# A change to a kernel

A Trainium2 kernel in raw Bass. Each change is traced through the code before it is run; then its result is given, and at the end why.

## The inputs

From the reference program:

~~~python
D_MODEL = 1024
BATCH = 1
SEQ = 512
DEPTH = 2
CTX_LEN = 256
GRID_W = 64
EPS = 1e-6
ROPE_BASE = 10000.0
Q_BLOCK = 128
f32 = jnp.float32
H_A = 4
DH_A = 64
DV_A = 2 * DH_A
A_W = H_A * DV_A
H_B = 4
DH_B = 128
B_W = H_B * DH_B
GDN_CHUNK = 64
CONV_K = 5
H_C = 8
DH_C = 128
WIN_R = 8
WIN_C = 16
MIX_ODD = H_C * DH_C
MIX_EVEN = A_W + B_W
EVEN_IN = 3 * A_W + 4 * B_W + 4 * H_B
EVEN_CUTS = [A_W, 2 * A_W, 3 * A_W, 3 * A_W + 3 * B_W, 3 * A_W + 4 * B_W]
FF_HIDDEN = ((8 * D_MODEL // 3 + 255) // 256) * 256
N_EVEN = (DEPTH + 1) // 2
N_ODD = DEPTH // 2
N_MIXERS = 3
PLE_DIM = 256
D_FF = 4 * D_MODEL
RMS_EPS = 1e-6
SC_WIDTH = 3
ATTN_HEAD_DIM = 128
ATTN_HEADS_PER_GROUP = D_MODEL // ATTN_HEAD_DIM
DILATED_PATTERNS = ((128, 1), (512, 4), (2048, 16))
N_ATTN_GROUPS = len(DILATED_PATTERNS)
ROPE_THETA = 500000.0
ROPE_DIM = ATTN_HEAD_DIM // 4
D_RNN = 1280
N_LRU_BLOCKS = 10
LRU_BLOCK = D_RNN // N_LRU_BLOCKS
LRU_CONV_WIDTH = 4
LRU_C = 8.0
_drawn_inputs = setup_inputs
def setup_inputs(seed=0):
    out = dict(first_inputs(seed))
    for name, value in second_inputs(seed + 1).items():
        if name != "x":
            out[name + "_2"] = value
    return out
def setup_inputs(seed=0):
    import zlib
    import numpy as np
    out = dict(_drawn_inputs(seed))
    spreads = {}
    factors = {'norm_mix': 7.424,
     'norm_ffn': 4.554,
     'diff_qk_gain': 8.0,
     'diff_lambda': 8.0,
     'diff_subln': 52.936,
     'gdn_norm': 8.0,
     'na_qk_gain': 8.0,
     'na_rpb': 64.0,
     'norm_ple_2': 200.0,
     'norm_mix_2': 7.492,
     'norm_mlp_2': 33.485,
     'p_2': 8.0,
     'attn_w_qkv_2': 3.185,
     'attn_w_o_2': 3.198,
     'ple_w_gate_2': 8.0,
     'ple_w_proj_2': 8.0}
    for name, (base, spread) in spreads.items():
        noise = np.random.default_rng([zlib.crc32(name.encode()), seed]).standard_normal(out[name].shape)
        drawn = base * np.exp(spread * noise) if base else spread * noise
        out[name] = __import__('jax').numpy.asarray(drawn.astype(out[name].dtype))
    for name, factor in factors.items():
        out[name] = (out[name] * factor).astype(out[name].dtype)
    return out
~~~

## The kernel

This version passes the check below. Parts that the changes do not touch are left out, as marked.

~~~python
from contextlib import ExitStack
import numpy as np
import concourse.bass as bass
from concourse import mybir
P = 128
D = 1024
KD = D // P
LAT, CTX = 512, 256
T = LAT + CTX
NT = T // P
HD = 128
FF = 2816
KF = FF // P
MLP = 4096
KM = MLP // P
GRID = 64
H_EVEN, H_ODD = 4, 8
EVEN_V, EVEN_B, EVEN_GATES = 1024, 1536, 3584
CONV, SCONV = 5, 3
OPS_STEPS = 9
LEVELS = 7
# ... lines 22 to 27 stand in the diff
LAM_INIT = 0.2
NRES = 4
RPB_R, RPB_C = 15, 31
RPB_PAD = 64
BW = 14 * GRID
F32 = mybir.dt.float32
I32 = mybir.dt.int32
ALU = mybir.AluOpType
ACT = mybir.ActivationFunctionType
AX = mybir.AxisListType.X
ds = bass.ds
def shape_constants():
    c = {}
    p = np.arange(P)
    c["ident"] = np.eye(P)
    c["ones"] = np.ones((P, P))
    c["sel32"] = (p[:, None] % 32 == np.arange(34)[None]) * 1.0
    c["half"] = (p[:, None] // 64 == p[None, :] // 64) * 1.0
    r = np.zeros((P, P))
    e = np.arange(0, P, 2)
    r[e + 1, e] = -1.0
    r[e, e + 1] = 1.0
    c["rotA"] = r
    c["upto"] = np.stack([p[:, None] <= p[None, :], p[:, None] >= p[None, :]], 1) * 1.0
    cols = np.arange(GRID)
    start = np.clip(cols - 8, 0, GRID - 16)
    ok = (cols[None] >= start[:, None]) & (cols[None] < start[:, None] + 16)
    c["near"] = np.tile(np.where(ok, 0.0, -BIGM), (2, 1))
    x = np.add.outer(np.arange(2 * NRES - 1) - 3, NRES * p).ravel()[None]
    ok = (x <= 4 * p[:, None]) & (x >= 4 * p[:, None] - 128)
    c["band"] = np.where(ok, 0.0, -BIGM)
    ok4 = p[None, :] <= p[:, None]
    ok16 = ok4 & ((p[:, None] - p[None, :]) % 4 == 0)
    c["dil"] = np.concatenate([np.where(ok4, 0.0, -BIGM), np.where(ok16, 0.0, -BIGM)], 1)
    inv = np.float32(10000.0) ** (-np.arange(16, dtype=np.float32) / np.float32(16))
    t = np.arange(LAT)
    row, col = (t // GRID).astype(np.float32), (t % GRID).astype(np.float32)
    ang = np.concatenate([row[:, None] * inv, col[:, None] * inv], 1)
    idx = (p % 64) // 2
    c["cosA"] = np.cos(ang)[:, idx].T
    c["sinA"] = np.sin(ang)[:, idx].T
    lev = []
    for b in range(LAST):
        w = 1 << b
        same = p[:, None] // (2 * w) == p[None, :] // (2 * w)
        low = same & (p[:, None] // w % 2 == 1) & (p[None, :] // w % 2 == 0)
        lev.append(np.stack([low.T, low], 1))
    c["levels"] = np.stack(lev, 1).reshape(P, LAST * 2 * P)
    invp = np.zeros((P, 1), np.float32)
    f = np.float32(500000.0) ** (np.float32(-2.0) * np.arange(16, dtype=np.float32) / np.float32(32))
    invp[:16, 0] = f
    invp[32:48, 0] = -f
    c["invp"] = invp
    return {k: np.ascontiguousarray(v.reshape(P, -1), np.float32) for k, v in c.items()}
def offsets(parts):
    at, out = 0, {}
    for name, width in parts:
        out[name] = (at, at + width)
        at += width
    return out, at
CONST_PARTS = [("ident", P), ("ones", P), ("sel32", 34), ("half", P), ("rotA", P), ("upto", 2 * P),
               ("near", GRID), ("dil", 2 * P), ("cosA", LAT), ("sinA", LAT),
               ("levels", LAST * 2 * P), ("invp", 1)]
COL_PARTS = [("norm_mix", 2 * KD), ("norm_ffn", 2 * KD), ("ada_b", 2 * 48), ("c", 2 * KD),
             ("diff_gain", 2), ("subln", 1), ("conv", CONV * 12), ("gdn_norm", 1), ("na_gain", 2),
             ("norm_mix_2", 2 * KD), ("norm_mlp_2", 2 * KD), ("norm_ple_2", 2 * KD),
             ("norm_final_2", KD), ("sconv", SCONV * KD)]
CONST_AT, CONST_N = offsets(CONST_PARTS)
COL_AT, COL_N = offsets(COL_PARTS)
CONST_FIRST = CONST_AT["half"][0]
MOD_FIRST, MOD_STEPS = 16, 5
LINEAR = [("even_qk", 2, 4), ("even_v", 1, 3), ("even_b", 4, 8),
          ("even_out", 2, 4), ("up0", 11, 0), ("down0", 6, 0), ("odd_v", 1, 6),
          ("near_qk", H_ODD // 2, 0), ("odd_out", 2, 4), ("up1", 11, 0), ("down1", 6, 0), ("sc_in", 6, 0),
          ("sc_out", 2, 4), ("mup0", 8, 0), ("mdown0", 8, 0), ("ple0", 2, 0), ("dil", 16, 8),
          ("dil_out", 2, 4), ("mup1", 8, 0), ("mdown1", 8, 0), ("ple1", 2, 0)]
FILLS, BUFS, _f, _b = {}, {}, 0, 0
for _name, _nf, _nb in LINEAR:
    FILLS[_name], BUFS[_name] = _f, _b
    _f, _b = _f + _nf, _b + _nb
# ... lines 108 to 128 left out
def views(nc, ctx):
# ... lines 130 to 138 left out
    psl = ctx.enter_context(nc.psum_tensor("ps_lin", [P, 2, 1024], F32))
# ... lines 140 to 157 left out
    m["levels"] = cut(const, CONST_AT["levels"][0], LAST, 2, P).bitcast(mybir.dt.uint32)
# ... lines 159 to 186 left out
    m["gL"], m["gX"], m["gY"] = (cut(h, i * 1536, 12, P) for i in range(3))
    m["gq"], m["gk"], m["gv"] = ([cut(t, i * T, T) for t in (x, big)] for i in range(3))
    m["kt"], m["gS"] = cut(big, 2304, NT, P), cut(big, 3072, 12, P)
# ... lines 190 to 226 left out
    for name, width in (("down0", T), ("down1", LAT)):
        m["DOWN"][name] = (m["HID"], width, m["STR"]["up" + name[-1]],
# ... lines 229 to 284 left out
def network(nc, a):
    with ExitStack() as ctx:
# ... lines 287 to 293 left out
        CYB, YCYB = ([v[:, u:u + 512] for u in (0, 512)] for v in (psl[:, 0, :], psl[:, 1, :]))
# ... lines 295 to 309 left out
        def _(sp):
# ... lines 311 to 419 left out
            def up_phase(l, prev):
                w = a["ffn_w_in"][l]
                strassen_fills(f"up{l}", prev,
# ... lines 423 to 543 left out
        def _(pe):
# ... lines 545 to 801 left out
            with pe.Fori(0, H_EVEN) as h:
# ... lines 803 to 815 left out
                def scores(i):
# ... lines 817 to 821 left out
                    for mp in range(2):
                        if i:
                            pe.wait_ge(s.d_exp, 12 * h + 2 * (i - 1) + mp + 1)
                        r = slice(64 * mp, 64 * mp + 64)
# ... lines 826 to 830 left out
                def turn(i):
# ... lines 832 to 835 left out
                    for b in range(0 if i < 4 else 4, NT):
                        c = slice(b * P, (b + 1) * P)
                        mm(psc[:, c], PR[z][:, c], m["DG"][:, z, :], start=True, stop=False)
                        last = mm(psc[:, c], PR[z + 1][:, c], m["DG"][:, z + 1, :], start=False, stop=True)
                    last.then_inc(s.d_turn, 1)
                scores(0)
                mod_slot(h, 1)
                for i in range(NT):
                    if i + 1 < NT:
                        scores(i + 1)
                    if i in (2, 4):
                        mod_slot(h, i // 2 + 1)
                    turn(i)
                pe.wait_ge(s.d_pt, 6 * h + 6)
                pe.wait_ge(s.d_v, h + 1)
                steps(psl[:, 0, 0:LAT], [(m["VH"][:, b, :], PT[:, b, 0:LAT]) for b in range(NT)])
                steps(psl[:, 0, LAT:T], [(m["VH"][:, 4 + b, :], m["PTC"][:, b, :]) for b in range(2)])\
                    .then_inc(s.d_pv, 1)
                def out_squares():
                    pe.wait_ge(s.d_osq, h + 1)
                    for u, v in parts(T):
                        last = mm(psc[:, u:v], ones, m["SQ"][:, 0, u:v], start=True, stop=True)
                    last.then_inc(s.d_oms, 1)
                later(h, 1, 1, between=out_squares)
                mod_slot(h, 4)
                pe.wait_ge(s.o_new, h + 1)
                later(h, 1, 0)
                mod_slot(h, 5)
            pe.wait_ge(s.mod_new, H_EVEN)
            gL, gX, gY, gS = (m[k] for k in ("gL", "gX", "gY", "gS"))
            for q in range(2):
                pe.wait_ge(buf_free[q], BUFS["even_out"])
            def over_tokens(places, rows):
                for ps, u, v in places:
                    last = mm(ps, ones, rows[:, u:v], start=True, stop=True)
                return last
            def delta_decay(n, d, places):
                pe.wait_ge(s.r_rb, 2 * n + d + 1)
                over_tokens(places, m["gD"][:, d * NT:(d + 1) * NT, :].rearrange("p a b -> p (a b)"))\
                    .then_inc(s.r_grow, 1)
            def delta_sums(n, j, places):
                pe.wait_ge(s.r_sq, 2 * n + j + 1)
                over_tokens(places, m["SQ"][:, j, :]).then_inc(s.r_ss, 1)
            def delta_out_sums(h, places):
                pe.wait_ge(s.r_osq, h + 1)
                over_tokens(places, m["SQ"][:, 0, :]).then_inc(s.r_oms, 1)
            def delta_head(h):
                gq, gk, gv, qg = (m[k][h % 2] for k in ("gq", "gk", "gv", "qg"))
                n = h + 1 if h + 1 < H_EVEN else None
                pe.wait_ge(s.r_norm, 2 * h + 2)
                if h:
                    pe.wait_ge(s.r_u_out, 12 * h)
                for t in range(NT):
                    c = slice(t * P, (t + 1) * P)
                    last = mm(psc[:, c], gk[:, c], gk[:, c], start=True, stop=True)
                last.then_inc(s.r_kk, 1)
                pe.wait_ge(s.r_diff, 2 * h + 2)
                pe.wait_ge(s.r_qe, 2 * h + 2)
                pe.wait_ge(s.r_conv, h + 1)
                if h:
                    pe.wait_ge(s.r_state, 12 * h)
                    pe.wait_ge(s.r_o, 12 * h)
                for t in range(NT):
                    last = pe.transpose(psl[:, 0, t * P:(t + 1) * P], gv[:, t * P:(t + 1) * P], ident)
                last.then_inc(s.r_vt, 1)
                if h:
                    delta_out_sums(h - 1, SIDE)
                for t in range(NT):
                    last = pe.transpose(psl[:, 1, t * P:(t + 1) * P], gk[:, t * P:(t + 1) * P], ident)
                last.then_inc(s.r_kt, 1)
                if h:
                    pe.wait_ge(s.r_oln, h)
                for t in range(NT):
                    c = slice(t * P, (t + 1) * P)
                    last = mm(psd[:, c], gk[:, c], gq[:, c], start=True, stop=True)
                last.then_inc(s.r_kq, 1)
                def products(e, g):
                    c = 3 * (e - 1) + g
                    if e == 1:
                        pe.wait_ge(s.r_l, 2 * h + (1 if g == 0 else 2))
                    pe.wait_ge(s.r_y, R_Y * h + (min(g + 1, 2) if e == 1 else 2 + c - 2))
                    if c >= 2:
                        pe.wait_ge(s.r_cy_out, R_CY * h + c - 1)
                    else:
# ... lines 920 to 926 stand in the diff
                    pe.wait_ge(s.r_cy_out, R_CY * h + c + 1)
                    pe.wait_ge(s.r_x, R_X * h + (min(g + 1, 2) if e == 1 else 2 + c - 2))
                    if c >= 2:
                        pe.wait_ge(s.r_y, R_Y * h + 2 + c - 1)
                    else:
# ... lines 932 to 966 stand in the diff
                    for g in range(3):
                        updates(e, g)
                    if n is not None and e == 2:
                        pe.wait_ge(s.r_kq_out, 2 * h + 2)
                        delta_sums(n, 0, SIDE)
                    if n is not None and e == 3:
                        pe.wait_ge(s.r_ln, 2 * n + 1)
                        delta_sums(n, 1, SIDE)
                    if n is not None and e == 4:
                        pe.wait_ge(s.r_ln, 2 * n + 2)
                        delta_decay(n, 0, SIDE)
                    if n is not None and e == 5:
                        pe.wait_ge(s.r_qe, 2 * n + 1)
                        delta_decay(n, 1, SIDE)
                for d in range(2):
                    pe.wait_ge(s.r_ops, OPS_STEPS * h + 4 + d)
                    pe.wait_ge(s.r_corner, 2 * h + d + 1)
                    for t in range(NT):
                        j = d * NT + t
                        last = mm(psl[:, d, t * P:(t + 1) * P], m["nwT"][:, j, :], gY[:, j, :], start=True, stop=True)
                    last.then_inc(s.r_w, 1)
                pe.wait_ge(s.r_ops, OPS_STEPS * (h + 1))
                pe.wait_ge(s.r_aqk, 2 * h + 2)
                for i in range(NT):
                    n = 12 * h + 2 * i
                    for d in range(2):
                        j = d * NT + TILES[d][i]
                        at = slice(d * 512, d * 512 + P)
                        if i == 0:
                            pe.wait_ge(s.r_w_out, 2 * h + d + 1)
                        else:
                            pe.wait_ge(s.r_state, n + d - 1)
                        last = mm(psc[:, at], gY[:, j, :], m["bv"][:, j, :], start=True, stop=(i == 0))
                        if i:
                            last = mm(psc[:, at], m["nwT"][:, j, :], m["gst"][:, d, :], start=False, stop=True)
                        last.then_inc(s.r_u, 1)
                    for d in range(2):
                        j = d * NT + TILES[d][i]
                        at = slice(d * 512, d * 512 + P)
                        pe.wait_ge(s.r_u_out, n + d + 1)
                        if i:
                            pe.wait_ge(s.r_o, n + d - 1)
                            mm(psl[:, d, 512:512 + P], m["gst"][:, d, :], qg[:, j, :], start=True, stop=False)
                        mm(psl[:, d, 512:512 + P], m["gu"][:, d, :], m["aqk"][:, j, :], start=(i == 0), stop=True)\
                            .then_inc(s.r_oT, 1)
                        mm(psl[:, d, 0:P], m["kg"][:, j, :], m["gu"][:, d, :], start=True, stop=True)\
                            .then_inc(s.r_kv, 1)
            for d in range(2):
                delta_decay(0, d, DECAY0[d])
            for j in range(2):
                delta_sums(0, j, SUMS0[j])
            for h in range(H_EVEN):
                delta_head(h)
            pe.wait_ge(s.r_u_out, 12 * H_EVEN)
            pe.wait_ge(s.r_state, 12 * H_EVEN)
            pe.wait_ge(s.r_o, 12 * H_EVEN)
            pe.wait_ge(s.o_new, 2 * H_EVEN - 1)
            begun("even_out", 0, 0, 2, T)
            delta_out_sums(H_EVEN - 1, whole(psc))
            begun("even_out", 0, 2, KD - 1, T)
            pe.wait_ge(s.o_new, 2 * H_EVEN)
            cols_phase("even_out", 2, T, O, ahead=1)
            square_sum("ffn0", T)
            strassen("up0", T, "ffn0")
            pe.wait_ge(s.up_new, KF)
            down_phase("down0")
            square_sum("mix1", T)
            values(BUFS["odd_v"], m["WV"], FILLS["odd_v"], norm_of="mix1")
            pe.wait_ge(s.v1_in, 32)
            values(BUFS["odd_v"] + 3, m["WV1"], width=2 * P)
            NPT, SB = m["NPT"], m["SB"]
            def raw_q(h, out):
                pe.wait_ge(ring_full[h % 2], 32 * (FILLS["near_qk"] + h // 2 + 1))
                steps(out, [(WC[h % 2][:, k, 0:P], H[:, k, 0:LAT]) for k in range(KD)]).then_inc(s.a_lin, 1)
            def raw_k(h, k0, k1):
                for k in range(k0, k1):
                    for u, v in parts(T):
                        last = mm(psd[:, u:v], WC[h % 2][:, k, P:2 * P], H[:, k, u:v], start=(k == 0), stop=(k == KD - 1))
                if k1 == KD:
                    last.then_inc(s.a_lin, 1)
# ... lines 1047 to 1165 left out
            def dil_scores(h, i):
# ... lines 1167 to 1169 left out
                r = slice(i * P, (i + 1) * P)
# ... lines 1171 to 1194 left out
            def dil_head(h, before):
                def slot(g):
                    n, e = base + 4 * h + g, ev + 4 * h + g
                    raw, ws, first = WC[g % 2], weights[g % 2], before is None and g == 0
                    def four(out, lhs, rhs, ready):
                        if g == 3:
                            for t in range(2):
                                c = slice(t * P, (t + 1) * P)
# ... lines 1203 to 1252 left out
                def v_tiles(par):
                    for t in (2 * par, 2 * par + 1):
                        tok = slice(t * P, (t + 1) * P)
# ... lines 1256 to 1301 left out
        def _(act):
# ... lines 1303 to 1440 left out
            gS, gD = m["gS"], m["gD"]
# ... lines 1442 to 1491 left out
            def delta_head(h):
# ... lines 1493 to 1504 left out
                for e in range(1, LEVELS):
                    for g in range(3 if e < LAST else 2):
                        c = 3 * (e - 1) + g
                        act.wait_ge(s.r_cy, R_CY * h + c + 1)
                        if e < LAST:
                            fn(four(gS, g), tiles(CYB[c % 2]), ACT.Copy).then_inc(s.r_cy_out, 1)
                        else:
                            lo, up = CORNER[g]
                            fn(half(gS, g)[up, :, lo], corners(CYB[c % 2][up, :]), ACT.Copy).then_inc(s.r_cy_out, 1)
                    if e == LAST:
                        for d in range(2):
                            lo, up = CORNER[d]
                            c = 3 * (LAST - 1) + d
                            act.wait_ge(s.r_ycy, R_CY * h + c + 1)
                            fn(half(m["gY"], d)[up, :, lo], corners(YCYB[c % 2][up, :]), ACT.Copy).then_inc(s.r_corner, 1)
# ... lines 1520 to 1596 left out
            def swiglu(l, width):
                _, _, ev, _ = STRASSEN[f"up{l}"]
# ... lines 1599 to 1601 left out
                strassen(f"up{l}", width, gate)
# ... lines 1603 to 1753 left out
            def dil_head(h, before):
# ... lines 1755 to 1764 left out
                for t in range(2):
                    c = slice(t * P, (t + 1) * P)
# ... lines 1767 to 1780 left out
        def _(dve):
# ... lines 1782 to 2105 left out
            def differences(n, d, places):
                dve.wait_ge(s.r_gh, n + 1)
                dve.wait_ge(s.r_grow, 2 * n + d + 1)
                for ps, u, v in places:
                    c = slice(d * NT + u // P, d * NT + v // P)
# ... lines 2111 to 2123 left out
            def delta_head(h):
                n = h + 1 if h + 1 < H_EVEN else None
                bh, gv = m["bh"][h % 2], m["gv"][h % 2]
                for d in range(2):
                    dve.wait_ge(s.r_kk, h + 1)
                    dve.wait_ge(s.r_decay, 2 * h + d + 1)
                    chain(tt(half(m["gL"], d), tiles(psc[:, 0:T]), half(gD, d), mul))
                    stt(half(m["gL"], d), half(m["gL"], d), -1.0, over_cols(bh[:, d * NT:(d + 1) * NT]), mul, mul)\
# ... lines 2132 to 2134 left out
                    dve.copy_predicated(half(m["gX"], d), over_tiles(m["levels"][:, 0, 1 - d, :]), half(m["gL"], d))\
                        .then_inc(s.r_x, 1)
                    dve.wait_ge(s.r_x, R_X * h + d + 1)
                    dve.transpose(half(m["gY"], d), half(m["gX"], d)).then_inc(s.r_y, 1)
# ... lines 2139 to 2141 left out
                for e in range(1, LEVELS):
                    if n is not None and e >= 5:
                        differences(n, e - 5, SIDE)
                    if 1 < e < LAST:
                        for g in range(3):
                            dve.wait_ge(s.r_y, R_Y * h + 2 + 3 * (e - 2) + g + 1)
                            dve.transpose(four(m["gX"], g), four(m["gY"], g)).then_inc(s.r_x, 1)
                    for g in range(3 if e < LAST else 0):
                        c = 3 * (e - 1) + g
                        dve.wait_ge(s.r_ycy, R_CY * h + c + 1)
                        dve.copy_predicated(by_pair(four(m["gY"], g)), level(e, g), by_pair(tiles(YCYB[c % 2])))\
                            .then_inc(s.r_y, 1)
                    if e == LAST - 1:
                        for d in range(2):
                            a, b = QUARTER[d]
                            dve.wait_ge(s.r_y, R_Y * h + 2 + 3 * (LAST - 1) - 1 + d)
                            dve.transpose(half(m["gX"], d)[b, :, a], half(m["gY"], d)[a, :, b]).then_inc(s.r_x, 1)
# ... lines 2159 to 2214 left out
            def swiglu(l, width):
                _, _, ev, _ = STRASSEN[f"up{l}"]
# ... lines 2217 to 2221 left out
                strassen(f"up{l}", width, lambda i, sl: (SQ[:, sl, 0:width], RS[:, sl, 0:width]), post,
# ... lines 2223 to 2490 left out
        def _(pool):
# ... lines 2492 to 2539 left out
            def eye(h):
                for d in range(2):
                    if h:
                        pool.wait_ge(s.r_ycy, R_CY * h - 1 + d)
                    else:
                        pool.wait_ge(s.r_kk, 1)
                    pool.tensor_copy(half(m["gX"], d), over_tiles(ident)).then_inc(s.r_eye, 1)
# ... lines 2547 to 2555 left out
            def decay_rows(n, h):
# ... lines 2557 to 2560 left out
                for d in range(2):
                    c = slice(d * NT, (d + 1) * NT)
# ... lines 2563 to 2688 left out
~~~

## The check

Each version is built for the chip and then run in the instruction-level simulator with its race detector on. The run must end, and the outputs must be finite and agree with the reference within bounds. A version can fail by a data race, a semaphore race, a deadlock, NaN or inf, wrong values, a read of memory that it has not written, or a refusal by the build. The simulator fills memory that was never written with NaN and refuses most reads of bytes that still belong to an earlier tile. The race detector takes semaphore waits and drains, with what follows from them, as order. Queue order serves between TensorE's matmuls and transposes, except in the row-tile case below; on another engine it does not order a compute instruction's write after an earlier compute instruction's read, whatever the distance. It also counts as data races, when nothing orders them, two engines on one PSUM bank and 32-partition quadrant, reads included; two matmuls from different row tiles of one tiling mode into one bank and quadrant; and two Pool instructions in which different Q7 cores both read or both write the same 16 partitions, the cores being counted from each operand's start partition. A wait on an engine's compute instruction covers its earlier compute instructions. Most reads of SBUF or PSUM bytes last written under another tensor's name are refused, padding included.

## Change 1, to the kernel above

~~~diff
--- before.py
+++ after.py
@@ -22,6 +22,7 @@
 LAST = LEVELS - 1
 R_CY, R_X, R_Y = 3 * (LAST - 1) + 2, 2 + 3 * (LAST - 2) + 2, 2 + 3 * (LAST - 1)
 QUARTER = [(slice(0, 32), slice(32, 64)), (slice(96, 128), slice(64, 96))]
+HALVES = [slice(0, 64), slice(64, 128)]
 CORNER = [(slice(64, 128), slice(0, 64)), (slice(0, 64), slice(64, 128))]
 BIGM = 1.0e30
 LN_EPS = 1e-6
@@ -920,7 +921,9 @@
                         pe.wait_ge(s.r_vt_out, h + 1)
                     for i in range(4):
                         j = 4 * g + i
-                        last = mm(CYB[c % 2][:, i * P:(i + 1) * P], gL[:, j, :], gY[:, j, :], start=True, stop=True)
+                        for r in HALVES if h or e > 1 else [slice(0, P)]:
+                            last = mm(CYB[c % 2][r, i * P + r.start:i * P + r.stop], gL[r, j, r], gY[r, j, r],
+                                      start=True, stop=True)
                     last.then_inc(s.r_cy, 1)
                 def updates(e, g):
                     c = 3 * (e - 1) + g
@@ -932,35 +935,39 @@
                         pe.wait_ge(s.r_kt_out, h + 1)
                     for i in range(4):
                         j = 4 * g + i
-                        last = mm(YCYB[c % 2][:, i * P:(i + 1) * P], gX[:, j, :], gS[:, j, :], start=True, stop=True)
+                        for r in HALVES if h or e > 1 else [slice(0, P)]:
+                            last = mm(YCYB[c % 2][r, i * P + r.start:i * P + r.stop], gX[r, j, r], gS[r, j, r],
+                                      start=True, stop=True)
                     last.then_inc(s.r_ycy, 1)
-                def last_products(d):
-                    lo, up = CORNER[d]
-                    c = 3 * (LAST - 1) + d
-                    pe.wait_ge(s.r_y, R_Y * h + 2 + 3 * (LAST - 1) - 1 + d)
-                    pe.wait_ge(s.r_cy_out, R_CY * h + c - 1)
+                def last_products():
+                    for d in range(2):
+                        c = 3 * (LAST - 1) + d
+                        pe.wait_ge(s.r_y, R_Y * h + 2 + 3 * (LAST - 1) - 1 + d)
+                        pe.wait_ge(s.r_cy_out, R_CY * h + c - 1)
                     for t in range(NT):
-                        j = d * NT + t
-                        last = mm(CYB[c % 2][up, t * 64:(t + 1) * 64], gL[lo, j, up], gY[lo, j, lo],
-                                  start=True, stop=True)
-                    last.then_inc(s.r_cy, 1)
-                def last_updates(d):
-                    lo, up = CORNER[d]
-                    c = 3 * (LAST - 1) + d
-                    pe.wait_ge(s.r_cy_out, R_CY * h + c + 1)
-                    pe.wait_ge(s.r_x, R_X * (h + 1) - 1 + d)
-                    pe.wait_ge(s.r_y, R_Y * h + 2 + c - 1)
+                        for d in range(2):
+                            (lo, up), j = CORNER[d], d * NT + t
+                            last = mm(CYB[(LAST - 1 + d) % 2][up, t * 64:(t + 1) * 64], gL[lo, j, up], gY[lo, j, lo],
+                                      start=True, stop=True)
+                            if t == NT - 1:
+                                last.then_inc(s.r_cy, 1)
+                def last_updates():
+                    for d in range(2):
+                        c = 3 * (LAST - 1) + d
+                        pe.wait_ge(s.r_cy_out, R_CY * h + c + 1)
+                        pe.wait_ge(s.r_x, R_X * (h + 1) - 1 + d)
+                        pe.wait_ge(s.r_y, R_Y * h + 2 + min(c, 3 * (LAST - 1) + 1) - 1)
                     for t in range(NT):
-                        j = d * NT + t
-                        last = mm(YCYB[c % 2][up, t * 64:(t + 1) * 64], gX[up, j, up], gS[up, j, lo],
-                                  start=True, stop=True)
-                    last.then_inc(s.r_ycy, 1)
+                        for d in range(2):
+                            (lo, up), j = CORNER[d], d * NT + t
+                            last = mm(YCYB[(LAST - 1 + d) % 2][up, t * 64:(t + 1) * 64], gX[up, j, up], gS[up, j, lo],
+                                      start=True, stop=True)
+                            if t == NT - 1:
+                                last.then_inc(s.r_ycy, 1)
                 for e in range(1, LEVELS):
                     if e == LAST:
-                        for d in range(2):
-                            last_products(d)
-                        for d in range(2):
-                            last_updates(d)
+                        last_products()
+                        last_updates()
                         continue
                     for g in range(3):
                         products(e, g)
~~~

### Trace

**Step 1. The hunks.**
- Constants: adds the name `HALVES`, two 64-row slices.
- `products`: each 128×128 matmul becomes two 64×64 diagonal ones, except at `h == 0, e == 1`. It touches `CYB` (`psl[:,0]`, two banks), `gL`, `gY` and `r_cy`.
- `updates`: the same split on `YCYB` (`psl[:,1]`, two banks), `gX`, `gS` and `r_ycy`.
- `last_products`: both `d` are merged, waits first, with `t` outer and `d` inner; `CYB`, `r_y`, `r_cy_out`, `r_cy`.
- `last_updates`: the same merge; `YCYB`, `r_cy_out`, `r_x`, `r_y` (with a `min`), `r_ycy`.
- The `e == LAST` branch makes two calls instead of four.

**Step 2. Are the new operands legal?** `gL[r, j, r]` is [64, 64], starting at partition 0 or 64. The output `CYB[c % 2][r, ...]` starts at 0 or 64 and has 64 columns. The Trainium skill's TensorE page takes the row tile from the inputs' start partition and the column tile from the output's, at 0/32/64/96. Here they are (0,0) and (64,64). The largest output column is 3·128+128 = 512, so each output stays within its bank. `slice(0, P)` has both `start` and `stop`. `h` comes from a Python `range`, so the conditional is resolved at build time. Legal.

**Step 3. Does dropping the off-diagonal halves change values?** At level e, `gY` and `gX` are block diagonal with blocks of 2^e, at most 32 for e ≤ 5. For output block [r, r], `gL.T @ gY` sums over k where `gY[k, r]` is nonzero, so k lies in r. Restricting K to r is exact. In `updates`, `gX.T @ gS` for [r, r] likewise needs only `gX[r, r]` and `gS[r, r]`. `copy_predicated` uses the mask of level e, with w = 2^e and `same` over 2w, at most 64 for e = 5. Every selected element is therefore inside a 64-diagonal block. The dropped halves are never selected, so the values stand.

**Step 4. Are unwritten PSUM bytes read?** ACT still copies all of `tiles(CYB[c % 2])`, and the predicated copy still takes all of `YCYB` as data. At h = 0, e = 1, c runs 0, 1, 2, so banks 0, 1, 0 are written with four full 128-column matmuls each: 512 columns, 128 partitions. The same holds for `YCYB`. From c = 3 on, the off-diagonal parts hold those finite results. At h = 1 the same banks hold transposes, `r_w` products or leftovers, all in `psl` under its own name. `start=True` clears bits and leaves data, and the four matmuls of one bank already cleared one another's bits before a full read. Stale values copied to `gS` off the diagonal are not read by the halved updates. The full form at h = 0, e = 1 reads a `gS` copied from full products. No NaN arises here.

**Step 5. Do the two row tiles collide in one bank?** In a group, row tile 0 writes partitions 0–63 (quadrants 0, 1) and row tile 64 writes 64–127 (quadrants 2, 3) of the same bank. The PSUM page gives an error for different row tiles in one bank × quadrant; it also quotes AWS's wider wording that different row tiles cannot share a bank at once. The stated check counts bank and quadrant, and these quadrants are disjoint.

**Step 6. Row-tile order between groups.** Queue order does not serve between different row tiles of one tiling mode in one bank and quadrant, so a wait or an explicit drain must. `CORNER[0]` is lo = 64:128, up = 0:64. The d = 0 corner product thus uses row tile 64 and writes quadrants 0, 1 of `CYB[1]`, where c = 13 was written by row tile 0. Is that ordered? With c = 15, the wait is `r_cy_out` ≥ 17h + 14, meaning ACT has copied c = 0..13, and ACT itself waited on `r_cy` for c = 13. That increment is on the last matmul of the group, and a wait on it covers earlier PE instructions. For d = 1, c = 16, bank 0, quadrants 2, 3: the previous writer is c = 14 in row tile 64, and the wait for 15 covers it. For the updates, d = 0 stays in row tile 0 on `YCYB[1]` and d = 1 in row tile 64 on `YCYB[0]`. Their `r_y` waits of 16 and 17 cover c = 13 and c = 14. Full-to-half transitions are ordered too: c = 2 at h = 0 and c = 3 wait `r_cy_out` 1 and 2, and `updates` waits `r_y` 2+c−1. Ordered.

**Step 7. Interleaved corners: banks and counts.** (LAST−1+d) % 2 = (5+d) % 2 gives 1, 0; c % 2 with c = 15, 16 also gives 1, 0. At t = 0..5 the two `d` alternate between different banks and different quadrants. At t = 5, d = 0 increments `r_cy` to 16, then d = 1 to 17 = `R_CY`. ACT can start reading `CYB[1]` at 16 while PE finishes `CYB[0]`; the banks differ. `r_ycy` behaves alike. The `min(c, 16)` yields 15 and 16, so it changes nothing.

**Step 8. Can the hoisted waits deadlock?** `last_products` waits `r_y` 16 and 17, produced from updates c = 13 and 14, issued at e = 5; `r_cy_out` 15 comes from c = 14. All precede it. `last_updates` waits `r_cy_out` 16 and 17: ACT's corner copies need only `r_cy` 16 and 17, both already issued. `r_x` 15 and 16 come from the `QUARTER` transposes, which need `r_y` 16 and 17 and sit in DVE's e = 5 pass. ACT does both `r_cy_out` copies before it waits on `r_ycy`. No cycle appears.

**Step 9. Consumers after the merge.** Pool's `eye(h)` waits `r_ycy` 17h−1+d, the previous head's 16th and 17th. The 16th fires after t = 5 of d = 0, so half 0 of `gX` has been fully read even though d = 1 has one matmul left, on half 1. ACT's corner write to `gY[up,:,lo]` follows `r_ycy`, hence all corner products that read `gY[lo, j, lo]`. ACT's rewrite of `gS` at the next level waits on `r_cy` of a product issued after the updates that read it.

**Step 10. The next writers of `psl`.** The `r_w` matmuls for d = 0 cover `psl[:,0]`; `last_updates` has already waited `r_cy_out` 17, so ACT has left `CYB`. For d = 1 they cover `psl[:,1]` after `r_corner` 2h+2, when both `YCYB` banks have been read. The definition of `SIDE` is not printed. At h ≥ 1 the half matmuls at c = 0 and 1 follow `r_vt_out`, and `r_kt_out` for updates, which order them after the transposes.

**Step 11. Weighing.** No fault was found. The riskiest new access is the corner product from row tile 64 into quadrants that row tile 0 wrote; `pe.wait_ge(s.r_cy_out, R_CY * h + c - 1)` closes it. The stale off-diagonal reads are closed by the full form at `h == 0, e == 1`. The forecast is a pass, with a small remainder for unprinted lines.

Verdict before the run: it passes the check (chance of passing: 87 in 100).

### Result

The version passed the check. It also gave the right result on a Trainium2 chip.

## Why change 1 passed

A near version read memory that it had not written, or went out of bounds:

~~~text
RuntimeError: Attempt to read data for psum tensor ps_lin (id: 1) accessed memory that's partially uninitialized
~~~

From that version to this one:

~~~diff
--- before.py
+++ after.py
@@ -922,5 +922,5 @@
                     for i in range(4):
                         j = 4 * g + i
-                        for r in HALVES:
+                        for r in HALVES if h or e > 1 else [slice(0, P)]:
                             last = mm(CYB[c % 2][r, i * P + r.start:i * P + r.stop], gL[r, j, r], gY[r, j, r],
                                       start=True, stop=True)
@@ -936,5 +936,5 @@
                     for i in range(4):
                         j = 4 * g + i
-                        for r in HALVES:
+                        for r in HALVES if h or e > 1 else [slice(0, P)]:
                             last = mm(YCYB[c % 2][r, i * P + r.start:i * P + r.stop], gX[r, j, r], gS[r, j, r],
                                       start=True, stop=True)
~~~

The easiest break is an unwritten read. The two halved matmuls of a 128-column tile fill only its two 64×64 diagonal quarters, yet ACT still copies the whole bank with `fn(four(gS, g), tiles(CYB[c % 2]), ACT.Copy)`, and the predicated copy takes all of `tiles(YCYB[c % 2])` as data.

The line that keeps it right is `for r in HALVES if h or e > 1 else [slice(0, P)]`. At `h == 0`, `e == 1`, c runs 0, 1, 2, so both 512-column banks of `CYB` and of `YCYB` are first written in full. Later the off-diagonal quarters hold old but written values.

The near version had plain `for r in HALVES` in both places and was refused for reading `ps_lin` "partially uninitialized". The message names no instruction. Likely the read is ACT's first copy from `CYB[1]`, since the printed writes before it, such as the transposes, stop at column 768 of 1024.

The values hold because level e has blocks of at most 32 (e ≤ 5), so selected elements lie inside a 64-row diagonal block. The stale quarters reach `gS` but the halved updates never read them. By the code's indices, the interleaved corners use different banks and disjoint quadrants.

The trace in hindsight. The forecast was right. Step 4 decided it: it found the whole-bank reads and the full first trip that covers them, which the near version's message confirms. Step 3 carries the values, and steps 6 to 8 the row-tile order and hoisted waits; their counts (17 for `R_CY`, 16 for `R_X`, waits of 14 and 15, then 16 and 17) recount correctly. One detail of step 6 is false: at h = 0, c = 2 belongs to e = 1 and is still in the full form, so the full-to-half changes of the two `CYB` banks come at c = 3 and c = 4, which wait for `r_cy_out` 2 and 3; its conclusion stands. The pass settles the open doubts for the check: the unprinted `SIDE` in step 10, and in step 5 the AWS wording that row tiles may not share a bank, against disjoint quadrants. The separate chip run gave the right result too.

To carry over. When a matmul is cut to the blocks that matter while its PSUM bank is still read whole, check that every byte of the bank was written once before the first such read, on the first trip above all.
